# Hybrid block: two gated FFNs around top-k attention and a recurrent mixer

A Trainium2 kernel in Tile, and a series of changes to it. Each change is traced through the code, then its result is given.

The kernel runs a gated feed-forward part, an attention and recurrence mixer, a second feed-forward part and a final norm on one NeuronCore. In the weight products each fp32 operand is split into a rounded part and a remainder, and TensorE adds three products per pair into PSUM. `ffn_up` multiplies its first weights directly (`product_direct`) and the rest as seven block products per unit, walking `stream` one product per step. ScalarE rounds, VectorE forms remainders and sums, `nc.sync` loads weights into the three `raw` tiles and into some of the sixty `slot` tiles, and `nc.gpsimd` issues accumulating DMAs. Under `tc.manual_schedule` the events of `ffn_up`, sorted by the times given to `at`, and the steps between them fix the order of instructions on every engine, and Tile adds the semaphores and gives out the slots.

## The inputs

The reference program's inputs, by name, type and shape:

~~~text
x: float32 [1, 512, 1024]
ffn1_norm: float32 [1, 1024]
ffn1_wg: float32 [1, 1024, 2816]
ffn1_wu: float32 [1, 1024, 2816]
ffn1_wd: float32 [1, 2816, 1024]
mix_norm: float32 [1, 1024]
w_in: float32 [1, 1024, 5032]
conv_w: float32 [1, 4, 1024]
conv_b: float32 [1, 1024]
rg_wa: float32 [1, 16, 64, 64]
rg_ba: float32 [1, 1024]
rg_wx: float32 [1, 16, 64, 64]
rg_bx: float32 [1, 1024]
rg_lam: float32 [1, 1024]
w_att_proj: float32 [1, 512, 1024]
w_rnn_proj: float32 [1, 1024, 1024]
w_out: float32 [1, 1024, 1024]
ffn2_norm: float32 [1, 1024]
ffn2_wg: float32 [1, 1024, 2816]
ffn2_wu: float32 [1, 1024, 2816]
ffn2_wd: float32 [1, 2816, 1024]
final_norm: float32 [1024]
~~~

## The kernel

This version passes the check below. Parts that the changes do not touch are left out, as marked.

~~~python
from contextlib import ExitStack
import numpy as np
import concourse.bass as bass
import concourse.tile as tile
from concourse import mybir
from concourse._compat import with_exitstack
from concourse.masks import make_identity
F32 = mybir.dt.float32
F32R = mybir.dt.float32r
AF = mybir.ActivationFunctionType
ALU = mybir.AluOpType
P = 128
S = 512
D = 1024
KD = D // P
DFF = 2816
KF = DFF // P
NH = 8
HD = 64
TOPK = 128
QB = 128
NQ = S // QB
EPS = 1e-6
NEG = -3.0e38
TAKEN = -3.4e38
SPLIT = -3.2e38
ENGINES = {mybir.EngineType.PE, mybir.EngineType.DVE, mybir.EngineType.Activation, mybir.EngineType.Pool, mybir.EngineType.SP}
EARLY, LATE, SLACK, HEADS = 0.3, 1.0, 1.5, 4
AHEAD = 3
SLACKI = 2.5
GROUP = 2
AS = 3
SLOTS = 60
RAWS = 3
QLAG = 10.0
WARM = 8
HS = S // 2
LEAD = 4
PLAIN, PAIRS, TAIL = 6, 8, 3
DIRECT1, DIRECT2 = 2, 4
SUMJOBS = 48
UNITS, SUMS_FROM, SUMS_PART, SUMS_STEPS, SUMS_TIME = 6, 37, 0.8, 44, 145
ORDER = """
i0 i1 k0 v0 e0 e1 q0 q1 x0 x1 x2 x3 g0 a0 x4 g1 g2 q2 q3 g3 r2 r3
x5 a1 x6 r4 g4 x7 a2 g5 g6 r5 r6 g7 a3 a4 a5 r7 a6 a7 R0 R1 R2 R3
R4 R5 R6 R7 A0 A1 A2 A3 A4 A5 A6 A7 O0 O1 O2 O3 O4 O5 O6 O7
"""
V_G1, V_GM, V_G2, V_GF = 0, 8, 16, 24
V_CW, V_CB, V_BA, V_BX, V_LAM = 32, 64, 72, 80, 88
NV = 96
class Plan:
    HOP = {"PE": 0.2, "DVE": 0.12, "ACT": 0.12, "POOL": 0.15, "SP": 0.0, "DMA": 0.0}
    SAME = 0.08
    def __init__(self):
        self.clear()
    def clear(self):
        self.time = dict.fromkeys(("PE", "DVE", "ACT", "POOL", "SP", "DMA"), 0.0)
        self.ready, self.read, self.writer, self.table = {}, {}, {}, None
        self.live = {}
    def seen(self, name, by):
        writer = self.writer.get(name)
        if writer is None:
            return -1.0
        return self.ready[name] + ((0.0 if by == "PE" else self.SAME) if writer == by else self.HOP[writer])
    def engine(self, which, engine):
        return Planned(self, which, engine)
    def add(self, which, cost, outs, ins):
        start = self.time[which]
        for i in ins:
            start = max(start, self.seen(i.name, which))
        for o in outs:
            start = max(start, self.ready.get(o.name, -1.0), self.read.get(o.name, -1.0))
        end = self.time[which] = start + cost
        for i in ins:
            self.read[i.name] = max(end, self.read.get(i.name, 0.0))
        for o in outs:
            self.ready[o.name], self.writer[o.name] = end, which
    def copy(self, out, src, by="SP"):
        size = int(np.prod(out.shape)) * 4
        self.add(by, 0.65, (), (src,))
        if out.shape[0] == P:
            for n in (self.ready, self.read):
                self.time[by] = max(self.time[by], n.get(out.name, 0.0))
        self.time["DMA"] = max(self.time["DMA"], self.time[by]) + size / 3.4e5
        self.writer[out.name] = "DMA"
        self.ready[out.name] = self.read[src.name] = self.time["DMA"] + (3.0 if out.shape[0] == P else QLAG)
    def take(self, tag, tile):
        self.live.setdefault(tag, {})[tile.name] = False
        return tile
    def drop(self, *tiles):
        for held in self.live.values():
            for t in tiles:
                if t.name in held:
                    held[t.name] = True
    def free(self, tag, bufs):
        held, now = self.live.setdefault(tag, {}), self.time["PE"]
        for n in [n for n, dropped in held.items() if dropped and self.read.get(n, 0.0) + 0.2 < now]:
            del held[n]
        return bufs - len(held)
class Planned:
    TABLES = {"Exp": "exp", "Tanh": "exp", "Silu": "silu", "Sqrt": "sqrt", "Sigmoid": "sigmoid"}
    def __init__(self, plan, which, engine):
        self.plan, self.which, self.engine = plan, which, engine
    def cost(self, name, aps, args, summed):
        n = int(np.prod(aps[0].shape[1:]))
        if self.which == "PE":
# ... lines 107 to 109 left out
            slow = 4 if aps[1].dtype == F32 or n < 256 else 1
            return max(n, 256 if slow == 1 else 128) * slow / 2400 + 0.0133
        if self.which == "ACT":
            table = self.TABLES.get(next((a.name for a in args if isinstance(a, AF)), None))
            held = self.plan.table
            same = not table or table == held or (table == "exp" and "Tanh" in str(args) and held in ("sigmoid", "silu"))
            self.plan.table = held if same else table
            load = 0.0 if same else 1.3
# ... lines 118 to 120 left out
        if self.which == "DVE":
            fast = name in ("tensor_scalar", "tensor_copy") and all(bass.MemoryType.PSUM not in str(a.space) for a in aps)
            more = 0.06 * any(a.shape[-1] == 1 for a in aps[1:]) + 0.09 * (aps[0].shape[0] < P)
            if name == "max":
                return 0.115 + int(np.prod(aps[1].shape[1:])) / 960
            more += {"match_replace": 0.1, "tensor_tensor_reduce": 0.03, "tensor_tensor_scan": n / 960}.get(name, 0.0)
            return 0.07 + more + n / (1920 if fast else 960)
        return n * {"tensor_scalar": 1.05, "scalar_tensor_tensor": 1.6, "memset": 1.0}.get(name, 2.25) / 1e3
    def dma_start(self, out, src, **kw):
        self.plan.copy(out, src, self.which)
        return self.engine.dma_start(out, src, **kw)
    def __getattr__(self, name):
        call = getattr(self.engine, name)
        def emit(*args, **kw):
            given = list(args) + list(kw.values())
            aps = [a for a in given if hasattr(a, "space")]
            outs = aps[:1] + ([kw["accum_out"]] if "accum_out" in kw else [])
            if name == "tensor_tensor_reduce":
                outs.append(args[-1])
            self.plan.add(self.which, self.cost(name, aps, given, "accum_out" in kw), outs, aps[1:])
            return call(*args, **kw)
        return emit
@with_exitstack
def hybrid_kernel(ctx, tc, xt, vec, w1u, w1d, wm, wki, wrg, watt, wrnn, wout, w2u, w2d, gf, out):
    nc = tc.nc
    plan = Plan()
    V, A = plan.engine("DVE", nc.vector), plan.engine("ACT", nc.scalar)
    G, T = plan.engine("POOL", nc.gpsimd), plan.engine("PE", nc.tensor)
    Q = plan.engine("SP", nc.sync)
    const = ctx.enter_context(tc.tile_pool(name="const", bufs=1))
    resid = ctx.enter_context(tc.tile_pool(name="resid", bufs=1))
    big = ctx.enter_context(tc.tile_pool(name="big", bufs=SLOTS))
    ptp = ctx.enter_context(tc.tile_pool(name="ptp", bufs=1))
    raw = ctx.enter_context(tc.tile_pool(name="raw", bufs=RAWS))
    wsp = ctx.enter_context(tc.tile_pool(name="wsp", bufs=3))
    tmp = ctx.enter_context(tc.tile_pool(name="tmp", bufs=4))
    patt = ctx.enter_context(tc.tile_pool(name="patt", bufs=3))
    small = ctx.enter_context(tc.tile_pool(name="small", bufs=4))
    psp = ctx.enter_context(tc.tile_pool(name="psp", bufs=4, space=bass.MemoryType.PSUM))
    scr = ctx.enter_context(tc.tile_pool(name="scr", bufs=1, space=bass.MemoryType.DRAM))
    f = lambda ap: ap.bitcast(F32)
    cnt = [0]
    moving = {}
    def nm(s):
        cnt[0] += 1
        return f"{s}_{cnt[0]}"
    def slot(dt=F32, name="s"):
        return plan.take("slot", big.tile([P, S], dt, tag="slot", name=nm(name)))
    def work(name="t", cols=S):
        return plan.take("tmp", tmp.tile([P, cols], F32, tag="tmp", name=nm(name)))
    def awork(name="a"):
        return patt.tile([P, S], F32, tag="att", name=nm(name))
    def psum(tag="mm"):
        return psp.tile([P, S], F32, tag=tag, name=nm(tag))
    def psaux():
        return psum("aux")
    vt = const.tile([P, NV], F32, name="vt")
    x = [resid.tile([P, S], F32, name=f"x{k}") for k in range(KD)]
    ident = const.tile([P, P], F32, name="ident")
    mean = const.tile([P, P], F32, name="mean")
    epst = const.tile([P, 1], F32, name="epst")
    acc = resid.tile([P, S], F32, name="acc")
    rstd = resid.tile([P, S], F32, name="rstd")
    def col(base, k):
        return vt[:, base + k:base + k + 1]
    WMAX = KD * P
    def wtiles(cols):
        r = raw.tile([P, WMAX], F32, tag="raw", name=nm("wr"))[:, :cols]
        h = wsp.tile([P, WMAX], F32R, tag="wh", name=nm("wh"))[:, :cols]
        l = wsp.tile([P, WMAX], F32R, tag="wl", name=nm("wl"))[:, :cols]
        return r, h, l
    def wsplit(r, h, l):
        A.activation(h, r, AF.Copy)
        V.tensor_sub(l, r, f(h))
    def wload(src, cols):
        r, h, l = wtiles(cols)
        Q.dma_start(r, src)
        wsplit(r, h, l)
        return h, l
    def mm3(ps, w, c, y, start, stop):
        h, l = w
        yh, yl = y
        T.matmul(ps, h[:, c], yh, start=start, stop=False)
        T.matmul(ps, h[:, c], yl, start=False, stop=False)
        T.matmul(ps, l[:, c], yh, start=False, stop=stop)
    def gemm(ps, w, ys, ks, first=True, last=True, m=P, since=0, upto=None):
        n = len(ks)
        for i, k in list(enumerate(ks))[since:upto]:
            mm3(ps, w, slice(i * m, (i + 1) * m), ys[k], first and i == 0, last and i == n - 1)
    def split(src, h, l):
        A.activation(h, src, AF.Copy)
        V.tensor_sub(l, src, f(h))
    def square(k, sq, E):
        if E is A:
            A.activation(sq, x[k], AF.Square)
        else:
            E.tensor_mul(sq, x[k], x[k])
# ... lines 218 to 232 left out
    def waits(which, *tiles, aux=0, att=0, slots=0, key=None, mm=0, tmps=0, late=LATE):
        return which, tiles, aux, att, slots, key, mm, tmps, late
    def norm_steps(*sums, blocks=range(NQ)):
        pc, n = psaux(), len(blocks)
        for i, a in enumerate(sums):
            if i:
                yield waits("PE", a)
            for j, b in enumerate(blocks):
                T.matmul(pc[:, j * QB:(j + 1) * QB], a[:, b * QB:(b + 1) * QB], mean, start=i + j == 0,
                         stop=i == len(sums) - 1 and j == n - 1)
        yield waits("ACT", pc)
        sd = small.tile([P, NQ], F32, tag="st", name=nm("sd"))[:, :n]
        A.activation(sd, pc.rearrange("p (b c) -> p b c", c=QB)[:, :n, 0], AF.Sqrt, bias=epst)
        yield waits("DVE", sd)
        rs = small.tile([P, NQ], F32, tag="m8", name=nm("rs"))[:, :n]
# ... lines 248 to 252 left out
        yield waits("ACT", pb)
        A.activation(rstd[:, blocks[0] * QB:(blocks[-1] + 1) * QB], pb, AF.Copy)
    def norm_rest(steps):
        for _ in steps:
            pass
    lo, hi = slice(0, HS), slice(HS, S)
    class Blocks:
        def __init__(self, a11, a12, a21, a22):
            self.a11, self.a12, self.a21, self.a22 = a11, a12, a21, a22
            self.s1, self.s2, self.s3, self.s4 = (scr.tile([P, S], F32, name=nm("scr")) for _ in range(4))
        def stages(self, queue=nc.sync):
# ... lines 264 to 271 left out
            ]
    def sums_in_turn(blocks, apart=1):
        lists = [b.stages(*[nc.gpsimd] * (apart > 1)) for b in blocks]
        return [[t for u, l in enumerate(lists) if 0 <= n - u <= 5 * apart and (n - u) % apart == 0
                 for t in l[(n - u) // apart]] for n in range(len(lists) + 5 * apart)]
    class Operands:
        def __init__(self, g):
            self.g, self.held, self.source = g, [], {}
            moving.update((n, []) for n in ("n11", "b21", "t2", "t1", "r", "q", "n22"))
            self.a, self.b, self.rs, self.qs = [], [], [], []
        def rounded(self, name, j, src, sign=1.0):
            if not self.held and not self.a[1:] and not moving["n11"]:
                for k in ("pth", "ptl"):
                    t = ptp.tile([P, NQ * S], F32R, tag=k, name=nm("cm"))
# ... lines 286 to 290 left out
            A.activation(o[:, lo], src, AF.Copy, scale=sign)
        def remainder(self, name, j):
            o = moving[name][j]
            V.tensor_sub(o[:, hi], self.source[name, j], f(o[:, lo]))
        def negated(self, name, j):
            if name == "n22":
                self.rounded("n22", j, self.b[j][:, hi], -1.0)
            o = moving[name][j]
            V.scalar_tensor_tensor(o[:, hi], self.source[name, j], -1.0, f(o[:, lo]), op0=ALU.mult, op1=ALU.subtract)
        def moved(self, name, j):
            src = {"t1": lambda j: self.a[j][:, hi], "r": self.r, "q": self.q}[name](j)
            self.rounded(name, j, src)
            o = moving[name][j]
            A.activation(o[:, hi], src, AF.Copy, scale=-1.0)
            G.dma_start(o[:, hi], src, accum_op=ALU.add)
        def r(self, j):
            return self.rs[j // 2][:, (lo, hi)[j % 2]]
        def q(self, j):
            return self.qs[j // 2][:, (lo, hi)[j % 2]]
        def scaled(self, j):
            for got, name, k in ((self.a, "ca", j), (self.b, "cb", j + KD // 2)):
                got.append(slot(F32, name))
                V.scalar_tensor_tensor(got[j], x[k], col(self.g, k), rstd, op0=ALU.mult, op1=ALU.mult)
            self.rounded("n11", j, self.a[j][:, lo], -1.0)
            self.rounded("b21", j, self.b[j][:, lo])
        def first(self, j):
            if j % 2 == 0:
                self.rs.append(slot(F32, "cr"))
            a, b = self.a[j], self.b[j]
            V.tensor_sub(self.r(j), a[:, hi], b[:, hi])
            V.tensor_sub(a[:, hi], a[:, hi], a[:, lo])
        def second(self, j):
            a, b = self.a[j], self.b[j]
            V.tensor_sub(a[:, lo], b[:, hi], a[:, hi])
            self.rounded("t2", j, a[:, lo])
        def third(self, j):
            if j % 2 == 0:
                self.qs.append(slot(F32, "cq"))
            V.tensor_sub(self.q(j), self.b[j][:, lo], self.a[j][:, lo])
    class W:
        pass
    WIDE = (2, 5, 3)
    def weight_blocks(wu, f0, first):
        H = KD // 2 * P
        got = {}
        for w in range(first, KF - f0):
            u, v = (wu[f0 + w // 2 * 2 + i, w % 2] for i in range(2))
            got[w] = Blocks(u[:, :H], u[:, H:], v[:, :H], v[:, H:])
        return got
    def ffn_up(y, wu, n0, tiles, hs, g, norm, norm_at, waiting=(), given=(), ahead=None, blocks={}, wide=()):
        H = KD // 2 * P
        f0 = n0 + tiles
        count = KF - f0
        ws = [W() for _ in range(count)]
        for w, o in enumerate(ws):
            o.j, o.blocks = w % 2, blocks.get(w)
            o.wide = range(1, 8) if o.blocks else wide if w > 1 else ()
        loaded, pairs = [0], {}
        direct = [(n, j) for n in range(n0, f0) for j in range(2)]
        raws, split_, sums, gates = list(given), [], [], []
        def fetch():
            if len(raws) < len(direct):
                r = raw.tile([P, WMAX], F32, tag="raw", name=nm("wr"))
                Q.dma_start(r, wu[direct[len(raws)]])
                raws.append(r)
        def round_direct(d):
            split_.append(tuple(wsp.tile([P, WMAX], F32R, tag=t, name=nm(t)) for t in ("wh", "wl")))
            A.activation(split_[d][0], raws[d], AF.Copy)
        def rest_direct(d):
            V.tensor_sub(split_[d][1], raws[d], f(split_[d][0]))
        def results_direct(g_, u_):
            tg, h = work("tg"), slot(F32, "h")
            V.tensor_mul(tg, g_, rstd)
            V.tensor_mul(h, u_, rstd)
            yield
# ... lines 366 to 369 left out
        def load():
            w = loaded[0]
            loaded[0] += 1
            o = ws[w]
            n = f0 + w // 2 * 2
            u, v = wu[n, o.j], wu[n + 1, o.j]
            if w < 2 or blocks and w + 2 >= min(blocks):
                o.x = slot(F32, "a11"), slot(F32, "a12")
                for b in range(2):
                    Q.dma_start(o.x[b], u[:, b * H:(b + 1) * H])
            else:
                x_ = raw.tile([P, WMAX], F32, tag="raw", name=nm("wr"))
                o.x = x_[:, :H], x_[:, H:]
                Q.dma_start(x_, u)
            o.s1, o.s3, o.a22 = (slot(F32, t) for t in ("s1", "s3", "a22"))
            Q.dma_start(o.s1, v[:, :H])
            Q.dma_start(o.s3, v[:, :H])
            Q.dma_start(o.a22, v[:, H:])
            yield
            G.dma_start(o.s1, v[:, H:], accum_op=ALU.add)
            G.dma_start(o.s3, u[:, :H], accum_op=ALU.add)
# ... lines 391 to 399 left out
        def add_weights(i):
            p, w = stream[i] if i < len(stream) else (0, 0)
            o = ws[w]
            if o.blocks:
                return
            if p == 6:
# ... lines 406 to 410 left out
        def formed(i):
            return i < len(stream) and ws[stream[i][1]].blocks
        def fetch_pair(i):
            if formed(i) or formed(i + 1):
                r = pairs[i // 2] = raw.tile([P, WMAX], F32, tag="raw", name=nm("wr"))
# ... lines 416 to 420 left out
        def prepare(i):
            if i >= LEAD:
                add_weights(i + 1)
            p, w = stream[i]
            o = ws[w]
            even = i // 2 * 2
            if i % 2 == 0:
                units.append([wsp.tile([P, WMAX], F32R, tag=t, name=nm(t)) for t in ("wh", "wl")])
            if formed(even) and formed(even + 1):
                if i % 2 == 0:
                    wsplit(pairs.pop(i // 2), *units[-1])
                    fetch_pair(i + 2 * RAWS)
                return
            h, l = (t[:, i % 2 * H:(i % 2 + 1) * H] for t in units[i // 2])
            if formed(i):
                wsplit(pairs[i // 2][:, i % 2 * H:(i % 2 + 1) * H], h, l)
            else:
                wsplit({1: lambda: o.x[0], 2: lambda: o.x[1], 6: lambda: o.s2, 5: lambda: o.s1, 7: lambda: o.s3,
                        4: lambda: o.a22, 3: lambda: o.s4}[p](), h, l)
            if i % 2:
                fetch_pair(even + 2 * RAWS)
        def products(i):
# ... lines 443 to 452 left out
            h, l = (t[:, i % 2 * H:(i % 2 + 1) * H] for t in units[i // 2])
            starts, opens = p in (1, 2, 5), dict(skip_group_check=p not in (1, 2, 5))
            ms = moving[{1: "n11", 2: "b21", 6: "t2", 5: "t1", 7: "r", 4: "q", 3: "n22"}[p]]
            for j, m in enumerate(ms if p in o.wide else ()):
                T.matmul(both, h[:, j * P:(j + 1) * P], m, start=starts and j == 0, stop=False, **opens)
            for j, m in enumerate(ms):
                c = slice(j * P, (j + 1) * P)
                if p not in o.wide:
                    T.matmul(acc_, h[:, c], m[:, lo], start=starts and j == 0, stop=False, **opens)
                    T.matmul(acc_, h[:, c], m[:, hi], start=False, stop=False, **opens)
                T.matmul(acc_, l[:, c], m[:, lo], start=False, stop=j == KD // 2 - 1, **opens)
        functions = []
        def function(t, o):
            if o.wide:
                functions.append(t)
            else:
                A.activation(t, t, AF.Silu)
        def joined(o, t):
            V.tensor_add(o, t[:, lo], t[:, hi])
        def results(p, o, first):
            if p == 1:
                o.t1, o.t2 = (work("tg"), work("tg")) if o.j == 0 else (awork("tu"), awork("tu"))
                A.activation(o.t1[:, lo], o.beta[:, lo], AF.Copy)
            elif p == 2:
                V.tensor_sub(o.t1[:, lo], o.p2[:, lo], o.t1[:, lo])
                if p in o.wide:
                    V.tensor_add(o.t1[:, lo], o.t1[:, lo], o.p2[:, hi])
            elif p == 6:
                A.activation(o.t1[:, hi], o.beta[:, lo], AF.Copy)
            elif p == 7:
                A.activation(o.t2[:, hi], o.beta[:, lo], AF.Copy)
                V.tensor_add(o.t2[:, hi], o.gamma[:, lo], o.t2[:, hi])
                if 5 in o.wide:
                    V.tensor_add(o.t2[:, hi], o.t2[:, hi], o.gamma[:, hi])
                if o.j:
                    o.h2 = slot(F32, "h")
                    V.tensor_mul(o.h2[:, hi], o.t2[:, hi], first.t2[:, hi])
                else:
                    function(o.t2[:, hi], o)
            elif p == 4:
                if o.j:
                    V.tensor_mul(o.h2[:, lo], o.beta[:, lo], first.t2[:, lo])
                else:
                    A.activation(o.t2[:, lo], o.beta[:, lo], AF.Silu)
            elif p == 3:
                V.scalar_tensor_tensor(o.t1[:, hi], o.gamma[:, lo], -1.0, o.t1[:, hi], op0=ALU.mult, op1=ALU.subtract)
                if p in o.wide:
                    V.tensor_sub(o.t1[:, hi], o.t1[:, hi], o.gamma[:, hi])
                if o.j:
# ... lines 502 to 506 left out
        def copies(p, o):
            if p == 1:
                o.t1, o.t2 = (work("tg"), work("tg")) if o.j == 0 else (awork("tu"), awork("tu"))
                o.c = slot(F32, "c")
                A.activation(o.c, o.beta, AF.Copy)
# ... lines 512 to 517 left out
            elif p == 4:
                A.activation(o.t2[:, lo], o.beta[:, hi], AF.Copy)
        def reads(p, o, first):
            if p == 2:
                V.tensor_sub(o.c, o.p2, o.c)
                joined(o.t1[:, lo], o.c)
            elif p == 7:
                V.tensor_add(o.g, o.gamma, o.g)
                joined(o.t2[:, hi], o.g)
                if o.j:
                    o.h2 = slot(F32, "h")
                    V.tensor_mul(o.h2[:, hi], o.t2[:, hi], first.t2[:, hi])
                else:
                    function(o.t2[:, hi], o)
            elif p == 4:
                V.tensor_add(o.t2[:, lo], o.beta[:, lo], o.t2[:, lo])
                if o.j:
                    V.tensor_mul(o.h2[:, lo], o.t2[:, lo], first.t2[:, lo])
                else:
                    function(o.t2[:, lo], o)
            elif p == 3:
                V.tensor_add(o.e, o.gamma, o.e)
                V.scalar_tensor_tensor(o.t1[:, hi], o.e[:, lo], -1.0, o.e[:, hi], op0=ALU.mult, op1=ALU.subtract)
                if o.j:
                    o.h1 = slot(F32, "h")
                    V.tensor_mul(o.h1, o.t1, first.t1)
                    hs.extend((o.h1, o.h2))
                else:
                    function(o.t1, o)
        def step(i):
            ready = functions[:]
            functions.clear()
            p, w = stream[i - 1] if i else (0, 0)
            o, first = ws[w], ws[w - 1]
            if p and o.blocks:
                copies(p, o)
                if p in (2, 3):
                    reads(p, o, first)
            elif p:
                results(p, o, first)
            if i + LEAD < len(stream):
                prepare(i + LEAD)
            if p and o.blocks and p not in (2, 3):
                reads(p, o, first)
            for t in ready:
                A.activation(t, t, AF.Silu)
        D, K = 24 * 0.2267, 3 * 0.2267
        T0, R = len(direct) * D, norm_at[-1] + 1.3
        ops, events, loads, direct_results = Operands(g), [], {}, {}
        at = lambda t, fn, *args: events.append((t, len(events), fn, args))
        def product_direct(d, k):
            if k == 0:
                sums.append(psum(("aux", "mm")[direct[d][0] % 2]))
            gemm(sums[d], split_[d], y, range(KD), since=k, upto=k + 1)
        def load_first(w):
            if w not in loads:
                loads[w] = load()
            next(loads[w], None)
        def result_direct(key, *banks):
            if banks:
                direct_results[key] = results_direct(*banks)
            next(direct_results[key], None)
        for d in range(len(direct)):
            for k in range(KD):
                at(d * D + k * K, product_direct, d, k)
        for t in norm_at:
            at(t, next, norm, None)
        for d in range(2, len(direct)):
            t = (d - 2) * D
            at(max(t, norm_at[-1]) + 0.1, round_direct, d)
            at(max(t, R + 2.5) + 1.2, rest_direct, d)
            if d + 1 < len(direct):
                at(max(t, R + 2.5) + 1.3, fetch)
        t = max(R, T0 - 21.5)
        for n, banks in enumerate(waiting):
            at(R + n, result_direct, "w%d" % n, *banks)
            at(R + 0.5 + n, result_direct, "w%d" % n)
            at(R + 4.6 + n / 2, result_direct, "w%d" % n)
            t = R + 2.4
        for w in range(2):
            at(max(0.3, T0 - 21.5) + 2.5 * w, load_first, w)
            at(max(0.32, T0 - 21.48) + 2.5 * w, load_first, w)
        for j in range(KD // 2):
            at(t, ops.scaled, j)
            at(t + 1.35, ops.first, j)
            at(t + 2.1, ops.negated, "n11", j)
            at(t + 2.5, ops.moved, "t1", j)
            t += 2.5
            at(T0 - 2.5, ops.remainder, "b21", j)
            at(T0 - 2.2, ops.second, j)
            at(T0 - 2.0 + 1.3 * j, ops.moved, "r", j)
            at(T0 - 0.6, ops.remainder, "t2", j)
            at(T0 + 4.3 + 1.4 * (j // 2), ops.third, j)
            at(T0 + 5.7 + 1.4 * (j // 2), ops.moved, "q", j)
            at(T0 + 13 + 1.4 * (j // 2), ops.negated, "n22", j)
        for i in range(LEAD):
            at(T0 - 3.5 + i // 2, prepare, i)
        at(T0 - 0.2, add_weights, LEAD)
        for d in range(0, len(direct), 2):
            t = T0 + 4.4 + 2.2 * (d + 4 - len(direct)) if d + 4 >= len(direct) else (d + 2) * D + 1
            at(t, lambda d=d: result_direct(d, *sums[d:d + 2]))
            at(t + 1.4, result_direct, d)
            at(t + 2.8, result_direct, d)
        def begin(until):
            while events and events[0][0] <= until:
                _, _, fn, args = events.pop(0)
                fn(*args)
        with tc.manual_schedule(engines=ENGINES):
            for _ in range(len(raws), RAWS + len(raws)):
                fetch()
            for d in range(2):
                round_direct(d)
                rest_direct(d)
                fetch()
            events.sort()
            load_ = iter(())
            for i in range(len(stream)):
                begin(T0 + i * 1.42)
                products(i)
                step(i)
                if ahead:
                    ahead(i - len(stream))
                if i % 14 == 12 and i // 14 < PLAIN:
                    halve(hs, i // 14)
                if blocks and i % 2 == 0:
                    sums_until(SUMS_PART + (1 - SUMS_PART) * min(1.0, i / SUMS_STEPS))
                if i % 7 == 1 and loaded[0] < count - len(blocks):
                    load_ = load()
                next(load_, None)
            step(len(stream))
            assert not functions and not events
    def halve(hs, n):
        if type(hs[n]) is not tuple:
            hh, hl = slot(F32R, "hh"), slot(F32R, "hl")
            split(hs[n], hh, hl)
            hs[n] = hh, hl
    class Down:
        pass
    def down_blocks(wd):
        part = lambda b, j: wd[b * (PAIRS // 2) + j // 2][:, j % 2 * S:(j % 2 + 1) * S]
        return [Blocks(*(part(b, j) for b in range(4))) for j in range(PAIRS)]
    def block_down(hs, wd, sums, blocks=None):
        d = Down()
        steps = [("D", 0, k) for k in range(PLAIN)] + [(p, j) for p in (1, 2, 5) for j in range(PAIRS)]
# ... lines 662 to 667 left out
        def task(i, *fs):
            tasks.setdefault(i, []).extend(fs)
        def block(b, j):
            i, half = b * (PAIRS // 2) + j // 2, j % 2 * S
            return wd[i][:, half:half + S]
        units, turned, ra, raws, s3, ones = {}, {}, {}, {}, {}, {}
        def source(i):
# ... lines 675 to 677 left out
            p, j = steps[i]
            b = blocks[j]
            return {1: b.a11, 2: b.a12, 3: b.s4, 4: b.a22, 5: b.s1, 6: b.s2, 7: b.s3}[p]
        def load_pair(i):
            raws[i] = raw.tile([P, WMAX], F32, tag="raw", name=nm("wr"))
            for n in range(2):
                Q.dma_start(raws[i][:, n * S:(n + 1) * S], source(i + n))
        def split_pair(i):
            units[i // 2] = [wsp.tile([P, WMAX], F32R, tag=t, name=nm(t)) for t in ("wh", "wl")]
            wsplit(raws.pop(i), *units[i // 2])
        def fetch(key, i):
            def load():
                raws[key] = raw.tile([P, WMAX], F32, tag="raw", name=nm("wr"))
                Q.dma_start(raws[key], wd[i])
            return load
        def unit(i, src):
            def split_():
                if i % 2 == 0:
                    units[i // 2] = [wsp.tile([P, WMAX], F32R, tag=t, name=nm(t)) for t in ("wh", "wl")]
                wsplit(src(), *(t[:, i % 2 * S:(i % 2 + 1) * S] for t in units[i // 2]))
            return split_
# ... lines 699 to 701 left out
            def subs():
                if j % 2 == 0:
                    ra[j // 2] = slot(F32, "cr")
                V.tensor_sub(ra[j // 2][:, (lo, hi)[j % 2]], a(j)[:, hi], b(j)[:, hi])
                V.tensor_sub(a(j)[:, hi], a(j)[:, hi], a(j)[:, lo])
            return subs
        SRC = {1: lambda j: a(j)[:, lo], 5: lambda j: a(j)[:, hi], 6: lambda j: a(j)[:, lo], 3: lambda j: b(j)[:, hi],
# ... lines 709 to 734 left out
        for i, st in enumerate(steps):
            if blocks and i % 2 == 0:
                task(i - 4, lambda i=i: split_pair(i))
                task(i - 9, lambda i=i: load_pair(i))
            if blocks:
                if st[0] != "D":
                    p, j = st
# ... lines 742 to 761 left out
                def base(j=j):
                    Q.dma_start(sums[j], block(2, j))
                def add(j=j):
                    G.dma_start(sums[j], block(3, j), accum_op=ALU.add)
                task(3 * j // 2 + 2, base)
                task(3 * j // 2 + 4, add)
            if p == 7:
                kept = scr.tile([P, S], F32, name=nm("scr"))
                task(5 * j - 90, lambda j=j, o=kept: nc.gpsimd.dma_start(o, block(2, j)))
                task(5 * j - 83, lambda j=j, o=kept: nc.gpsimd.dma_start(o, block(0, j), accum_op=ALU.add))
                def fetch_sum(j=j, o=kept):
                    s3[j] = slot(F32, "s3")
                    Q.dma_start(s3[j], o)
                task(i - 13, fetch_sum)
            if p == 6:
                def one(j=j):
                    ones[j] = work("a1")
                    Q.dma_start(ones[j], block(0, j))
                def second(j=j):
                    V.tensor_add(sums[j], sums[j], ones[j])
                task(i - 9, one)
                task(i - 5, second)
            if p == 3:
                def fourth(j=j):
                    G.dma_start(sums[j], block(1, j), accum_op=ALU.add)
# ... lines 787 to 790 left out
        for n, (first, last, key, i) in enumerate(used):
            at = first - 5
            if n >= RAWS:
                at = max(at, used[n - RAWS][1])
            assert at < first
            task(at, fetch(key, i))
        def tasks_at(i):
            for t in tasks.pop(i, ()):
                t()
        d.steps, d.index, d.tasks, d.tasks_at, d.units, d.turned = steps, index, tasks, tasks_at, units, turned
        return d
    ADDS = {1: [(0, 0, -1)], 5: [(1, 1, 1)], 6: [(1, 0, -1)], 3: [(1, 0, -1)], 7: [(1, 1, 1)], 2: [(0, 0, 1)], 4: [(0, 1, 1)]}
    CHAIN = {6: 1, 7: 1, 4: 1, 3: 5}
# ... lines 804 to 809 left out
    WS = [wtiles(KD * P) for _ in range(3)]
    WP = [psum() for _ in range(3)]
# ... lines 812 to 814 left out
    CH = 2
    for k in range(KD):
        if k:
            Q.dma_start(x[k], xt[k])
        if k % CH == 0:
            c = slice(k * P, (k + CH) * P)
            for i in range(3):
                (nc.scalar if i and not k else Q).dma_start(WS[i][0][:, c], wsrc[i][:, c])
    warm = small.tile([P, 1], F32, tag="st", name="warm")
    A.activation(warm, epst, AF.Silu)
    AH = [ptp.tile([P, NQ * S], F32, tag=k, name=nm("ahead")) for k in ("pth", "ptl")]
    AH = [t[:, i * WMAX:(i + 1) * WMAX] for t in AH for i in range(2)]
    for r, src in zip(AH, (w1u[1, 1], w1u[2, 0], w1u[2, 1], w1u[3, 0])):
        Q.dma_start(r, src)
    def given(r):
        h, l = (wsp.tile([P, WMAX], F32R, tag=t, name=nm(t)) for t in ("wh", "wl"))
        wsplit(r, h, l)
        return h, l
    y = []
    pu = psum()
    with tc.manual_schedule(engines=ENGINES):
# ... lines 836 to 845 left out
        for i in range(3):
            for k in range(KD - CH, KD):
                mm3(WP[i], WS[i][1:], slice(k * P, (k + 1) * P), y[k], False, k == KD - 1)
            if not i:
                w = given(AH[0])
        for k in range(KD // 2, KD):
            norm_sum(k)
# ... lines 853 to 858 left out
    d1 = block_down(hs, w1d, sums)
    ffn_up(y, w1u, 2, DIRECT1, hs, V_G1, norm1, (-0.5, -0.4, -0.3, 0.3), ((WP[0], WP[1]), (WP[2], pu)), AH[1:], d1.tasks_at, wide=WIDE)
    BLOCKS2D = down_blocks(w2d)
    BLOCKS2U = weight_blocks(w2u, DIRECT2, UNITS)
    sum_moves = [t for g in sums_in_turn(BLOCKS2U.values(), 2) for t in g]
    moved_sums = [0]
    beat = const.tile([P, 8], F32, name="beat")
    paces = []
    def sums_until(part):
        if moved_sums[0] < part * len(sum_moves):
            c = len(paces) % 8
            paces.append(beat[:, c:c + 1])
            nc.vector.memset(paces[-1], 0.0)
            nc.gpsimd.tensor_copy(paces[-1], paces[-1])
        while moved_sums[0] < part * len(sum_moves):
            move, o, s_ = sum_moves[moved_sums[0]]
            move(o, s_)
            moved_sums[0] += 1
    cc = const.tile([P, 8], F32, name="cc")
    hb = vt[:, V_BX:V_BX + 8]
    def decay():
# ... lines 880 to 895 left out
        V.tensor_mul(cc, cc, s_)
        V.tensor_scalar(z, lam, -1.0, 0.0, op0=ALU.mult, op1=ALU.max)
        V.scalar_tensor_tensor(cc, cc, 2.0, z, op0=ALU.mult, op1=ALU.add)
        V.tensor_scalar(cc, cc, -8.0, None, op0=ALU.mult)
# ... lines 900 to 906 left out
    def columns(job):
        return 4 if job[0] == "A" else KD, 40 if job[0] == "k" else P
    def mixer_fetch():
        if len(mixer_raws) < len(jobs):
            job = jobs[len(mixer_raws)]
            n, m = columns(job)
            r = raw.tile([P, WMAX], F32, tag="raw", name=nm("wr"))
            Q.dma_start(r[:, :n * m], kinds[job[0]](int(job[1:])))
            mixer_raws.append(r)
    def mixer_begin():
        if len(mixer_begun) < len(jobs):
            n, m = columns(jobs[len(mixer_begun)])
            r = mixer_raws[len(mixer_begun)]
            h, l = (wsp.tile([P, WMAX], F32R, tag=t, name=nm(t)) for t in ("wh", "wl"))
# ... lines 921 to 941 left out
    def chain1(p, m):
        key = CHAIN.get(p, p), m // 2
        if key not in banks1:
            banks1[key] = psum("aux" if p == 2 else "mm")
        return banks1[key][:, (lo, hi)[m % 2]]
# ... lines 947 to 967 left out
    def result1(p, m, s_, half, sign):
        r = x[half * KD // 2 + m][:, (lo, hi)[s_]]
        V.scalar_tensor_tensor(r, chain1(p, m), 0.5 * sign, r, op0=ALU.mult, op1=ALU.add)
# ... lines 971 to 1002 left out
    with tc.manual_schedule(engines=ENGINES):
# ... lines 1004 to 1006 left out
        for i in range(last):
            if i == 0:
                for k in ("pth", "ptl"):
                    t = ptp.tile([P, NQ * S], F32, tag=k, name=nm("sm"))
# ... lines 1011 to 1050 left out
    def aux():
        return plan.take("aux", psaux())
    def main():
        return plan.take("mm", psum())
    def att(name):
        return plan.take("att", awork(name))
# ... lines 1057 to 1132 left out
    def top_keys():
        for _ in range(1, NQ):
# ... lines 1135 to 1139 left out
            for r in range(TOPK // 8):
                m8 = small.tile([P, 8], F32, tag="m8", name=nm("m8"))
# ... lines 1142 to 1147 left out
    def head(qb, half, j, out, before):
# ... lines 1149 to 1153 left out
        KH, KL = KV
# ... lines 1155 to 1161 left out
        st = small.tile([P, 4], F32, tag="st", name=nm("st"))
# ... lines 1163 to 1183 left out
        if not out:
            out["n"] = 0
            for k in ("pth", "ptl"):
                out[k] = ptp.tile([P, NQ * S], F32R, tag=k, name=nm(k)).rearrange("p (b c) -> p b c", c=S)
# ... lines 1188 to 1233 left out
    def idle():
        plan.time["PE"] += 3 * S / 2.4e3
        idles.append(1)
        assert len(idles) < 500, [(i[0], i[1]) for i in follow + active]
        tick()
# ... lines 1239 to 1284 left out
    wi = const.tile([P, NQ * 8], F32, name="wi")
    KI = slot(F32R, "KI")
    QI = []
    for k in ("pth", "ptl"):
        q = ptp.tile([P, NQ * S], F32R, tag=k, name=nm("QI"))
        QI.extend(q[:, j * S:(j + 1) * S] for j in range(4))
    KV, VV, QS = [], [], []
    gates, ATT, rnn, hrec, RN, SGR, SGA, M, MS, y2 = [], [], [], [], [], [], [], [], [], []
    YN = []
# ... lines 1294 to 1348 left out
    def key_value(ps):
# ... lines 1350 to 1354 left out
        KH, KL = slot(F32R, "KH"), slot(F32R, "KL")
# ... lines 1356 to 1452 left out
    GK, GC = (2 / np.pi) ** 0.5, 0.044715
# ... lines 1454 to 1522 left out
        def then(ps):
            V.scalar_tensor_tensor(x[t], ps, 0.5, x[t], op0=ALU.mult, op1=ALU.add)
            plan.drop(ps)
            yield waits("ACT", x[t], slots=2, tmps=1)
            y2.append(norm_tile(t, V_G2))
        return then
    class Late:
        def __init__(self, got):
            self.got = got
        def __getitem__(self, k):
            while len(self.got()) <= k:
                idle()
            return self.got()[k]
    AT = []
# ... lines 1537 to 1575 left out
    def turn(k):
        if k == 0:
            for t in ("pth", "ptl"):
                xr.append(ptp.tile([P, NQ * S], F32, tag=t, name=nm("xr")).rearrange("p (m c) -> p m c", m=2))
# ... lines 1580 to 1585 left out
    def chain(p, m):
        key = CHAIN.get(p, p), m
        if key not in banks:
            banks[key] = psum("aux" if p == 2 else "mm")
        return banks[key]
# ... lines 1591 to 1611 left out
    def rows(m, half):
        return xr[m // 2][:, m % 2, half * S:(half + 1) * S]
# ... lines 1614 to 1628 left out
    def gains():
        for half in range(2):
            gb.append(slot(F32, "gb"))
            Q.dma_start(gb[-1], gf[half * S:(half + 1) * S].partition_broadcast(P))
    st_ = lambda name, tag: small.tile([P, 4], F32, tag=tag, name=nm(name))
    def squares(m, half, ss, E=A):
        sq, r = work("sq"), rows(m, half)
        if E is A:
            A.activation(sq, r, AF.Square, accum_out=ss)
        else:
            V.tensor_tensor_reduce(sq, r, r, 1.0, 0.0, ALU.mult, ALU.add, ss)
    norms = {}
    def norm_first(m, half):
        ss = norms[m] = st_("ss", "st")
        squares(m, half, ss[:, 0:1])
        V.tensor_scalar(ss[:, 1:2], ss[:, 0:1], 1.0 / D, EPS, op0=ALU.mult, op1=ALU.add)
    def norm_second(m, half):
        squares(m, half, norms[m][:, 2:3])
        norm_root(m)
    def norm_root(m):
        ss = norms[m]
        A.activation(ss[:, 3:4], ss[:, 2:3], AF.Sqrt, scale=1.0 / D, bias=ss[:, 1:2])
        rs = norms[m] = st_("rs", "m8")
        V.reciprocal(rs[:, 0:1], ss[:, 3:4])
    def weighted(m):
        r = rows(m, 0)
        V.tensor_mul(r, r, gb[0])
    def scaled(m, E=Q):
        rs, o = norms[m][:, 0:1], [slot(F32, "o") for _ in range(2)]
        A.activation(o[0], rows(m, 0), AF.Copy, scale=rs)
        E.dma_start(out[m * QB:(m + 1) * QB, :S], o[0])
        V.scalar_tensor_tensor(o[1], rows(m, 1), rs, gb[1], op0=ALU.mult, op1=ALU.mult)
        Q.dma_start(out[m * QB:(m + 1) * QB, S:], o[1])
# ... lines 1662 to 1701 left out
def _tiles(w, kt, m=P):
    k, n = w.shape
    return w.reshape(kt, P, n // m, m).transpose(2, 1, 0, 3).reshape(n // m, P, kt * m)
def _cols(v):
    return v.reshape(-1, KD, P).transpose(2, 0, 1).reshape(P, -1)
def _layout(i):
    def blocks(d):
        t = d[0].reshape(KF, P, 2, S)
        pairs = t[PLAIN:].reshape(PAIRS // 2, 2, 2, P, 2, S).transpose(4, 2, 0, 3, 1, 5).reshape(2 * PAIRS, P, 2 * S)
        plain = t[:PLAIN].reshape(PLAIN // 2, 2, P, 2, S).transpose(3, 0, 2, 1, 4).reshape(PLAIN, P, 2 * S)
        return np.concatenate([pairs, plain])
# ... lines 1713 to 1737 left out
def kernel(**inputs):
# ... lines 1739 to 1742 left out
    args = [nc.dram_tensor(k, v.shape, mybir.dt.from_np(v.dtype), kind="ExternalInput").ap() for k, v in arrays.items()]
    args.append(nc.dram_tensor("out", (S, D), F32, kind="ExternalOutput").ap())
# ... lines 1745 to 1749 left out
~~~

## The check

Each version is built for the chip and then run in the instruction-level simulator with its race detector on. The run must end, and the outputs must be finite and agree with the reference within bounds. A version can fail by a data race (a PSUM bank conflict among them), a semaphore race, a deadlock, NaN or inf, wrong values, a read of memory that it has not written, or a refusal by the build. The simulator fills memory that was never written with NaN and refuses most reads of bytes that still belong to an earlier tile. Tile gives a tile its slot at its first write; tiles of one tag take their slots in the order in which the code first writes them, while other ready work may be reordered; a deadlock over slots is found when the kernel is built.

## Change 1, to the kernel above

~~~diff
--- before.py
+++ after.py
@@ -37,9 +37,9 @@
 HS = S // 2
 LEAD = 4
 PLAIN, PAIRS, TAIL = 6, 8, 3
-DIRECT1, DIRECT2 = 2, 4
+DIRECT1, DIRECT2 = 4, 4
 SUMJOBS = 48
-UNITS, SUMS_FROM, SUMS_PART, SUMS_STEPS, SUMS_TIME = 6, 37, 0.8, 44, 145
+UNITS, SUMS_FROM, SUMS_PART, DIRECT_PART, SUMS_STEPS, SUMS_TIME = 6, 37, 0.8, 0.1, 44, 145
 ORDER = """
 i0 i1 k0 v0 e0 e1 q0 q1 x0 x1 x2 x3 g0 a0 x4 g1 g2 q2 q3 g3 r2 r3
 x5 a1 x6 r4 g4 x7 a2 g5 g6 r5 r6 g7 a3 a4 a5 r7 a6 a7 R0 R1 R2 R3
@@ -344,7 +344,7 @@
         ws = [W() for _ in range(count)]
         for w, o in enumerate(ws):
             o.j, o.blocks = w % 2, blocks.get(w)
-            o.wide = range(1, 8) if o.blocks else wide if w > 1 else ()
+            o.wide = range(1, 8) if o.blocks else wide
         loaded, pairs = [0], {}
         direct = [(n, j) for n in range(n0, f0) for j in range(2)]
         raws, split_, sums, gates = list(given), [], [], []
@@ -586,30 +586,31 @@
             t = (d - 2) * D
             at(max(t, norm_at[-1]) + 0.1, round_direct, d)
             at(max(t, R + 2.5) + 1.2, rest_direct, d)
-            if d + 1 < len(direct):
+            if d >= len(given):
                 at(max(t, R + 2.5) + 1.3, fetch)
-        t = max(R, T0 - 21.5)
         for n, banks in enumerate(waiting):
             at(R + n, result_direct, "w%d" % n, *banks)
             at(R + 0.5 + n, result_direct, "w%d" % n)
             at(R + 4.6 + n / 2, result_direct, "w%d" % n)
-            t = R + 2.4
         for w in range(2):
-            at(max(0.3, T0 - 21.5) + 2.5 * w, load_first, w)
-            at(max(0.32, T0 - 21.48) + 2.5 * w, load_first, w)
+            at(R + 2.7 + 2.7 * w, load_first, w)
+            at(R + 2.72 + 2.7 * w, load_first, w)
+        if blocks:
+            for d in range(1, 7):
+                at(R + 2.5 + 5.4 * d, sums_until, SUMS_PART + DIRECT_PART * d / 6)
         for j in range(KD // 2):
+            t = T0 - 30 + 4.2 * j
             at(t, ops.scaled, j)
             at(t + 1.35, ops.first, j)
             at(t + 2.1, ops.negated, "n11", j)
             at(t + 2.5, ops.moved, "t1", j)
-            t += 2.5
-            at(T0 - 2.5, ops.remainder, "b21", j)
-            at(T0 - 2.2, ops.second, j)
-            at(T0 - 2.0 + 1.3 * j, ops.moved, "r", j)
-            at(T0 - 0.6, ops.remainder, "t2", j)
-            at(T0 + 4.3 + 1.4 * (j // 2), ops.third, j)
-            at(T0 + 5.7 + 1.4 * (j // 2), ops.moved, "q", j)
-            at(T0 + 13 + 1.4 * (j // 2), ops.negated, "n22", j)
+            at(T0 - 12 + 0.6 * j, ops.remainder, "b21", j)
+            at(T0 - 10 + 0.8 * j, ops.second, j)
+            at(T0 - 9 + 1.3 * j, ops.moved, "r", j)
+            at(T0 - 4.4 + 0.6 * j, ops.remainder, "t2", j)
+            at(T0 - 6 + 1.4 * (j // 2), ops.third, j)
+            at(T0 - 3.6 + 1.3 * j, ops.moved, "q", j)
+            at(T0 + 11 + 1.4 * (j // 2), ops.negated, "n22", j)
         for i in range(LEAD):
             at(T0 - 3.5 + i // 2, prepare, i)
         at(T0 - 0.2, add_weights, LEAD)
@@ -628,7 +629,8 @@
             for d in range(2):
                 round_direct(d)
                 rest_direct(d)
-                fetch()
+                if not given:
+                    fetch()
             events.sort()
             load_ = iter(())
             for i in range(len(stream)):
@@ -640,7 +642,7 @@
                 if i % 14 == 12 and i // 14 < PLAIN:
                     halve(hs, i // 14)
                 if blocks and i % 2 == 0:
-                    sums_until(SUMS_PART + (1 - SUMS_PART) * min(1.0, i / SUMS_STEPS))
+                    sums_until(SUMS_PART + DIRECT_PART + (1 - SUMS_PART - DIRECT_PART) * min(1.0, i / SUMS_STEPS))
                 if i % 7 == 1 and loaded[0] < count - len(blocks):
                     load_ = load()
                 next(load_, None)
~~~

The change doubles `DIRECT1`, makes units 0 and 1 use `wide`, moves the loads, `Operands` steps and part of the sums to new times, and alters when direct weights are fetched. Two things are to be checked: whether each `Silu` deferred through `functions` is emitted before unit 1 reads `first.t2` or `first.t1`, and whether `slot` tiles taken earlier always find a free place in `big`.

In `step`, `ready` takes what `functions` held at entry, `results` runs next, and `for t in ready` emits the `Silu` calls last. With `WIDE` set, `function` only appends unit 0's `o.t2[:, hi]`, so that `Silu` is emitted at the end of the following step. The last `n22` tiles are made at `T0` + 12.4, which `begin(T0 + i * 1.42)` reaches at i = 9. Product 3 of unit 0 therefore cannot stand at index 6: units 0 and 1 alternate, product by product. Unit 1's product 7 falls in that following step, and `V.tensor_mul(o.h2[:, hi], o.t2[:, hi], first.t2[:, hi])` is issued before the in-place `Silu`. Half of `h2` is multiplied by the raw gate.

Up to `T0` + 0.3, `slot` takes 16 tiles of `y`, 8 `ca` and `cb`, 2 `cr`, 2 `cq`, 16 operand tiles beyond the eight in `ptp`, 10 from the two loads, 2 `s2` and 4 `h`. That is 60 of 60, and `y` is last read at `T0 - K`. The places suffice, but `hs` carries wrong values.

Verdict: it gives wrong values.

Result: the version gave wrong values.

~~~text
output 0 (1, 512, 1024): relative error 5.663e-01 (under 2e-2 is asked for); farthest at (0, 261, 819): -61.42059326171875 for 28.0541934967041
~~~

## Change 2, to the kernel above

~~~diff
--- before.py
+++ after.py
@@ -344,7 +344,7 @@
         ws = [W() for _ in range(count)]
         for w, o in enumerate(ws):
             o.j, o.blocks = w % 2, blocks.get(w)
-            o.wide = range(1, 8) if o.blocks else wide if w > 1 else ()
+            o.wide = range(1, 8) if o.blocks else wide
         loaded, pairs = [0], {}
         direct = [(n, j) for n in range(n0, f0) for j in range(2)]
         raws, split_, sums, gates = list(given), [], [], []
~~~

The change gives units 0 and 1 of `ffn_up` the same `wide` setting as the later units without `blocks`. Two things are to be checked: whether each `Silu` that `function` puts into `functions` for unit 0 is emitted before unit 1 multiplies by `first.t2` or `first.t1`, and whether `results` adds both halves of every bank that a wide product fills.

`function` emits its `Silu` at once only when `o.wide` is empty; otherwise it appends to `functions`. `step` copies that list into `ready` at entry and emits `ready` at its end, so a gate appended in one step gets its `Silu` at the end of the next. The last `n22` tiles come at `T0` + 14.4, which `begin(T0 + i * 1.42)` first covers at i = 11. Product 3 of unit 0, one of only seven, cannot come earlier, so the stream alternates units 0 and 1 product by product. The step after unit 0's product 7 handles unit 1's, and its `V.tensor_mul(o.h2[:, hi], o.t2[:, hi], first.t2[:, hi])` precedes the `Silu` in the code. Tile keeps that order, and `h2` receives the raw gate.

`WIDE` is (2, 5, 3). `results` adds `o.p2[:, hi]` for 2, adds `o.gamma[:, hi]` at product 7 when 5 is wide, and subtracts `o.gamma[:, hi]` for 3. Both halves are summed, so the late `Silu` alone corrupts what the first pair puts into `hs`.

Verdict: it gives wrong values.

Result: the version gave wrong values.

~~~text
output 0 (1, 512, 1024): relative error 5.683e-01 (under 2e-2 is asked for); farthest at (0, 459, 137): -105.80999755859375 for -11.3944673538208
~~~

## Change 3, to the kernel above

~~~diff
--- before.py
+++ after.py
@@ -37,9 +37,9 @@
 HS = S // 2
 LEAD = 4
 PLAIN, PAIRS, TAIL = 6, 8, 3
-DIRECT1, DIRECT2 = 2, 4
+DIRECT1, DIRECT2 = 4, 4
 SUMJOBS = 48
-UNITS, SUMS_FROM, SUMS_PART, SUMS_STEPS, SUMS_TIME = 6, 37, 0.8, 44, 145
+UNITS, SUMS_FROM, SUMS_PART, DIRECT_PART, SUMS_STEPS, SUMS_TIME = 6, 37, 0.8, 0.1, 44, 145
 ORDER = """
 i0 i1 k0 v0 e0 e1 q0 q1 x0 x1 x2 x3 g0 a0 x4 g1 g2 q2 q3 g3 r2 r3
 x5 a1 x6 r4 g4 x7 a2 g5 g6 r5 r6 g7 a3 a4 a5 r7 a6 a7 R0 R1 R2 R3
@@ -344,7 +344,7 @@
         ws = [W() for _ in range(count)]
         for w, o in enumerate(ws):
             o.j, o.blocks = w % 2, blocks.get(w)
-            o.wide = range(1, 8) if o.blocks else wide if w > 1 else ()
+            o.wide = range(1, 8) if o.blocks else wide
         loaded, pairs = [0], {}
         direct = [(n, j) for n in range(n0, f0) for j in range(2)]
         raws, split_, sums, gates = list(given), [], [], []
@@ -559,6 +559,9 @@
                 prepare(i + LEAD)
             if p and o.blocks and p not in (2, 3):
                 reads(p, o, first)
+            if not w:
+                ready += functions
+                functions.clear()
             for t in ready:
                 A.activation(t, t, AF.Silu)
         D, K = 24 * 0.2267, 3 * 0.2267
@@ -586,30 +589,31 @@
             t = (d - 2) * D
             at(max(t, norm_at[-1]) + 0.1, round_direct, d)
             at(max(t, R + 2.5) + 1.2, rest_direct, d)
-            if d + 1 < len(direct):
+            if d >= len(given):
                 at(max(t, R + 2.5) + 1.3, fetch)
-        t = max(R, T0 - 21.5)
         for n, banks in enumerate(waiting):
             at(R + n, result_direct, "w%d" % n, *banks)
             at(R + 0.5 + n, result_direct, "w%d" % n)
             at(R + 4.6 + n / 2, result_direct, "w%d" % n)
-            t = R + 2.4
         for w in range(2):
-            at(max(0.3, T0 - 21.5) + 2.5 * w, load_first, w)
-            at(max(0.32, T0 - 21.48) + 2.5 * w, load_first, w)
+            at(R + 2.7 + 2.7 * w, load_first, w)
+            at(R + 2.72 + 2.7 * w, load_first, w)
+        if blocks:
+            for d in range(1, 7):
+                at(R + 2.5 + 5.4 * d, sums_until, SUMS_PART + DIRECT_PART * d / 6)
         for j in range(KD // 2):
+            t = T0 - 30 + 4.2 * j
             at(t, ops.scaled, j)
             at(t + 1.35, ops.first, j)
             at(t + 2.1, ops.negated, "n11", j)
             at(t + 2.5, ops.moved, "t1", j)
-            t += 2.5
-            at(T0 - 2.5, ops.remainder, "b21", j)
-            at(T0 - 2.2, ops.second, j)
-            at(T0 - 2.0 + 1.3 * j, ops.moved, "r", j)
-            at(T0 - 0.6, ops.remainder, "t2", j)
-            at(T0 + 4.3 + 1.4 * (j // 2), ops.third, j)
-            at(T0 + 5.7 + 1.4 * (j // 2), ops.moved, "q", j)
-            at(T0 + 13 + 1.4 * (j // 2), ops.negated, "n22", j)
+            at(T0 - 11 + 0.6 * j, ops.remainder, "b21", j)
+            at(T0 - 8.5 + 0.8 * j, ops.second, j)
+            at(T0 - 7.4 + 1.3 * j, ops.moved, "r", j)
+            at(T0 - 4.4 + 0.6 * j, ops.remainder, "t2", j)
+            at(T0 - 1.2 + 1.4 * (j // 2), ops.third, j)
+            at(T0 + 1 + 1.2 * j, ops.moved, "q", j)
+            at(T0 + 11 + 1.4 * (j // 2), ops.negated, "n22", j)
         for i in range(LEAD):
             at(T0 - 3.5 + i // 2, prepare, i)
         at(T0 - 0.2, add_weights, LEAD)
@@ -628,7 +632,8 @@
             for d in range(2):
                 round_direct(d)
                 rest_direct(d)
-                fetch()
+                if not given:
+                    fetch()
             events.sort()
             load_ = iter(())
             for i in range(len(stream)):
@@ -640,7 +645,7 @@
                 if i % 14 == 12 and i // 14 < PLAIN:
                     halve(hs, i // 14)
                 if blocks and i % 2 == 0:
-                    sums_until(SUMS_PART + (1 - SUMS_PART) * min(1.0, i / SUMS_STEPS))
+                    sums_until(SUMS_PART + DIRECT_PART + (1 - SUMS_PART - DIRECT_PART) * min(1.0, i / SUMS_STEPS))
                 if i % 7 == 1 and loaded[0] < count - len(blocks):
                     load_ = load()
                 next(load_, None)
~~~

The change doubles `DIRECT1`, widens units 0 and 1, empties `functions` within the step when `w` is 0, and retimes fetches, loads, sums and `Operands` steps. Two things are to be checked: whether unit 0's `Silu` calls precede unit 1's reads of `first.t1` and `first.t2`, and whether the new `fetch` conditions load every direct weight before `round_direct` indexes `raws`.

In a step with `w` equal to 0, `results` may append unit 0's gate to `functions`. The lines under `if not w:` then move it into `ready`, and `for t in ready` emits the `Silu` in that same step. Unit 1's multiplication by `first` is issued in a step of its own, after unit 0's. Every such `Silu` therefore precedes the read, and Tile orders VectorE behind it.

In the printed call `given` has three entries and `direct` eight. The preamble fetches entries 3, 4 and 5, and the timed `fetch` of d = 3 at 6.74 and d = 4 at 12.18 takes 6 and 7. Their `round_direct` calls stand at 21.9 and 27.3. Each timed fetch follows the `rest_direct` that frees its `raw` slot, at 6.64 and 12.08. The `slot` loads at 4.3 and 7.0 thus stand behind fetches whose slots earlier work frees, so the `h` written at 11.88 can be placed. With `given` empty, the two preamble fetches and the later timed ones load the same entries as before.

Verdict: it passes the check.

Result: the version passed the check.

## Change 4, on top of change 3

~~~diff
--- before.py
+++ after.py
@@ -589,7 +589,7 @@
             t = (d - 2) * D
             at(max(t, norm_at[-1]) + 0.1, round_direct, d)
             at(max(t, R + 2.5) + 1.2, rest_direct, d)
-            if d >= len(given):
+            if d + 1 < len(direct):
                 at(max(t, R + 2.5) + 1.3, fetch)
         for n, banks in enumerate(waiting):
             at(R + n, result_direct, "w%d" % n, *banks)
~~~

The change makes the timed `fetch` follow every `rest_direct` from `d` equal to 2 except the last, instead of only those with `d >= len(given)`. Two things are to be checked: whether each `rest_direct` that frees a `raw` slot can run without needing `slot` tiles whose loads queue behind the waiting `fetch`, and whether `raws` holds each weight before `round_direct` uses it.

In the printed call `direct` has eight entries and `given` three, held in `ptp`. The preamble fetches entries 3, 4 and 5, which fill the three `raw` slots. The timed `fetch` of d = 2 at 5.4 takes entry 6, and `rest_direct(3)` at 6.64 frees its slot. The `fetch` of d = 3 at 6.74 takes entry 7, while 4, 5 and 6 hold all three slots, so it waits for `rest_direct(4)`.

That call stands at 12.08 on VectorE, behind `result_direct(0)` at 11.88, which writes a new `slot` tile `h`. `load_first(1)` at 7.0 writes five `slot` tiles before `h` in the code, so `h` gets no place until they are written. Their `Q.dma_start` calls stand behind entry 7's on `nc.sync`. The Trainium skill's page "DMA: Bandwidth & Descriptors" states that waits happen on the issuing sequencer, before dispatch, so they never issue. Fetch, `rest_direct(4)`, `h` and load wait in a ring.

`raws` itself holds every entry in order before its `round_direct`; the slot wait decides.

Verdict: it deadlocks.

Result: the version deadlocked.

~~~text
DeadlockException: Deadlock detected!
Tile wr_77_444 (needed by I-445, InstDMACopy from kernel.py::131) is waiting for a slot of tag 'raw' of pool 'raw' (bufs=3); all of that tag's slots are held by wr_52_356, wr_53_358, wr_73_429.
If the tiles on a line above must be live at the same time, raise bufs= for their tag or give some of them another tag.
  line 1750, in kernel: with tile.TileContext(nc) as tc:
~~~

## Change 5, on top of change 3

~~~diff
--- before.py
+++ after.py
@@ -607,12 +607,12 @@
             at(t + 1.35, ops.first, j)
             at(t + 2.1, ops.negated, "n11", j)
             at(t + 2.5, ops.moved, "t1", j)
-            at(T0 - 11 + 0.6 * j, ops.remainder, "b21", j)
-            at(T0 - 8.5 + 0.8 * j, ops.second, j)
-            at(T0 - 7.4 + 1.3 * j, ops.moved, "r", j)
+            at(T0 - 12 + 0.6 * j, ops.remainder, "b21", j)
+            at(T0 - 10 + 0.8 * j, ops.second, j)
+            at(T0 - 9 + 1.3 * j, ops.moved, "r", j)
             at(T0 - 4.4 + 0.6 * j, ops.remainder, "t2", j)
-            at(T0 - 1.2 + 1.4 * (j // 2), ops.third, j)
-            at(T0 + 1 + 1.2 * j, ops.moved, "q", j)
+            at(T0 - 6 + 1.4 * (j // 2), ops.third, j)
+            at(T0 - 3.6 + 1.3 * j, ops.moved, "q", j)
             at(T0 + 11 + 1.4 * (j // 2), ops.negated, "n22", j)
         for i in range(LEAD):
             at(T0 - 3.5 + i // 2, prepare, i)
~~~

The change moves `remainder` of `b21`, `second`, `third` and the `moved` calls for `r` and `q` to earlier times. Two things are to be checked: whether the earlier `cq` and `q` tiles get `slot` space without waiting on a release that comes later in the code, and whether each `third` still follows the `second` that rewrites `a[:, lo]`.

`third` now takes its `cq` tiles at `T0` - 6 and `T0` - 4.6, and `moved` takes the `q` tiles from `T0` - 3.6 on. Up to `T0` + 0.3, `slot` takes 16 tiles of `y`, 8 `ca` and `cb`, 2 `cr`, 2 `cq`, 16 operand tiles beyond the eight in `ptp`, 10 from the loads, 2 `s2` and 4 `h`: 60 of 60. The reads of `y` that come later in the code are `product_direct` calls on TensorE. Their last weight is complete with `rest_direct(7)` at 28.4, before `T0` - 6 = 37.5. TensorE can therefore finish with `y` without anything from VectorE or ScalarE issued after that, and no wait closes on itself.

`second(j)` rewrites `a[:, lo]` at `T0` - 10 + 0.8j, ending at `T0` - 7.6, before the first `third`. The older contents are last read by `negated("n11", 3)` at `T0` - 15.3. Each `q` is moved after its `third`: columns 0 and 1 from `T0` - 3.6, columns 2 and 3 from `T0` - 1. `remainder` of `b21` at `T0` - 12 follows `scaled(3)` at `T0` - 17.4.

Verdict: it passes the check.

Result: the version passed the check.

## Change 6, on top of change 3

~~~diff
--- before.py
+++ after.py
@@ -595,14 +595,11 @@
             at(R + n, result_direct, "w%d" % n, *banks)
             at(R + 0.5 + n, result_direct, "w%d" % n)
             at(R + 4.6 + n / 2, result_direct, "w%d" % n)
+            t = R + 2.4
         for w in range(2):
-            at(R + 2.7 + 2.7 * w, load_first, w)
-            at(R + 2.72 + 2.7 * w, load_first, w)
-        if blocks:
-            for d in range(1, 7):
-                at(R + 2.5 + 5.4 * d, sums_until, SUMS_PART + DIRECT_PART * d / 6)
+            at(max(0.3, T0 - 21.5) + 2.5 * w, load_first, w)
+            at(max(0.32, T0 - 21.48) + 2.5 * w, load_first, w)
         for j in range(KD // 2):
-            t = T0 - 30 + 4.2 * j
             at(t, ops.scaled, j)
             at(t + 1.35, ops.first, j)
             at(t + 2.1, ops.negated, "n11", j)
~~~

The change returns `load_first` to times based on `T0 - 21.5`, drops the timed `sums_until` calls, and starts all four `Operands` columns at one `t` set before the loop. Two things are to be checked: whether `t` holds a usable time in both `ffn_up` calls, and whether the `cm` tiles in `ptp` can wait for the `given` tiles without blocking the `rest_direct` that frees them.

In the printed call `waiting` has two entries, so `t` is `R + 2.4` = 4.0, after the last norm step at 0.3 writes `rstd`. Without `waiting`, `t` keeps the value from the loop over `d`: `(7 - 2) * D` = 27.2, later than the `T0 - 30` = 13.5 of the version it starts from. The last event, `moved("t1")` at 29.7, still precedes `remainder` of `b21` at `T0 - 11` = 32.5. Equal times are sorted by `len(events)`, so the columns are appended in order of `j`.

The `cm` tiles use tags `pth` and `ptl`, one slot each, held by the `ahead` tiles. Their last reader is `rest_direct(2)`, on VectorE at 5.3. ScalarE waits for it in `rounded` at 4.0. Between those times VectorE gets only the `scaled` operations, which write `slot` tiles and read nothing from `cm`; the first reader of `cm` is `negated` at 6.1. The rounding that `rest_direct(2)` needs is on ScalarE at 0.4. VectorE passes 5.3 and frees the tiles. The loads at 22.0 and 24.5 stand behind fetches at 6.74 and 12.18 whose slots are already freed. The `sums_until` at i = 0 asks for the same 0.9 of the sums as the last dropped call.

Verdict: it passes the check.

Result: the version passed the check.
